# Two-layer trunk: gated recurrence, stick-breaking and dilated attention, final RMS norm

A Trainium2 kernel in Tile, and a series of changes to it. Each change is traced through the code, then its result is given.

The kernel runs two layers over 256 rows of width 1024, then applies a final RMS norm. Each weight chunk arrives by DMA and is split into a rounded part `hi` and a remainder `lo`, and `mm3` sums three products in PSUM to recover precision. In each layer `proj_a` and `proj_b` project `xh` and `xl`; a gated recurrence, `stick_breaking` and two `dilated` calls fill `yh` and `yl`; `out_mm` accumulates the output block and VectorE adds it to `xres`. TensorE does the matmuls and transposes, ScalarE the activations, VectorE most elementwise work, and GpSimd part of a small parameter computation. Tiles come from tagged pools with fixed slot counts, and access tracking orders readers and writers, with a few manual edges fixing the order of interleaved matmuls.

## The inputs

The reference program's inputs, by name, type and shape:

~~~text
x: float32 [1, 256, 1024]
norm_gain: float32 [2, 1024]
w_in: float32 [2, 1024, 3584]
conv_w: float32 [2, 4, 256]
conv_b: float32 [2, 256]
gate_a_w: float32 [2, 4, 64, 64]
gate_a_b: float32 [2, 4, 64]
gate_x_w: float32 [2, 4, 64, 64]
gate_x_b: float32 [2, 4, 64]
lru_lambda: float32 [2, 256]
w_out: float32 [2, 1024, 1024]
final_gain: float32 [1024]
~~~

## The kernel

This version passes the check below.

~~~python
from contextlib import ExitStack
import numpy as np
import concourse.bass as bass
import concourse.tile as tile
from concourse import mybir
from concourse._compat import with_exitstack
F32 = mybir.dt.float32
F32R = mybir.dt.float32r
BF16 = mybir.dt.bfloat16
AF = mybir.ActivationFunctionType
ALU = mybir.AluOpType
P = 128
S = 256
D = 1024
L = 2
NT = S // P
NK = D // P
HD = 64
NHA = 8
NHC = 4
EPS = 1e-6
LRU_C = 8.0
BIG = 1e30
NCH = 18
AHEAD = 2
WST = 5
SCR = 8
C_ID = 0
C_NM = 128
C_CM = 512
C_TRI = 640
C_W = 768
SM_P = 16
SM_W = 512
SHUF = list(range(8, 16)) + list(range(0, 8)) + list(range(16, 32))
CH_AV, CH_CV, CH_BX, CH_BG, CH_AG, CH_CG, CH_CQ, CH_CK, CH_AQ, CH_AK, CH_O = 0, 2, 3, 4, 5, 7, 8, 9, 10, 12, 14
@with_exitstack
def trunk_kernel(ctx: ExitStack, tc: tile.TileContext, x, xt, wpack, prm_d, gatew, gains, consts, rope, out):
    nc = tc.nc
    act, dve, pe, gps = nc.scalar, nc.vector, nc.tensor, nc.gpsimd
    cst = ctx.enter_context(tc.tile_pool(name="cst", bufs=1))
    wst = ctx.enter_context(tc.tile_pool(name="wst", bufs=WST))
    wsp = ctx.enter_context(tc.tile_pool(name="wsp", bufs=4))
    sb = ctx.enter_context(tc.tile_pool(name="sb", bufs=1))
    wk = ctx.enter_context(tc.tile_pool(name="wk", bufs=2))
    pp = ctx.enter_context(tc.tile_pool(name="pp", bufs=4, space=bass.MemoryType.PSUM))
    at = ctx.enter_context(tc.tile_pool(name="at", bufs=1, space=bass.MemoryType.PSUM))
    def psum(pool, tag):
        return pool.tile([P, 512], F32, name=tag, tag=tag)
    def scr(w):
        return wk.tile([P, 512], F32, name="scr", tag="scr", bufs=SCR)[:, 0:w]
    def dep(inst, on):
        tc.add_manual_dep(inst.ins, on.ins.name,
                          mybir.DependencyInfo(mybir.DependencyClass.NoSync, mybir.DependencyReason.DATA))
        return inst
    def table(name):
        return tc.keep_in_program_order(act.preload_act_table_set(name))
    def v2(a, n=2):
        return a.rearrange("p (b t) -> p b t", b=n)
    nl = act.preload_act_table_set("natural_log_exp_and_others")
    xh = sb.tile([P, NK, S], F32R, name="xh", tag="xh")
    xl = sb.tile([P, NK, S], F32R, name="xl", tag="xl")
    def load_chunk(l, c, parts=2, between=None):
        hi = wsp.tile([P, 2048], F32R, name="whi", tag="whi")
        lo = wsp.tile([P, 2048], F32R, name="wlo", tag="wlo")
        w = 2048 // parts
        for i in range(parts):
            if between:
                between(i)
            st = wst.tile([P, 1024], F32, name="st", tag="st")
            nc.sync.dma_start(out=st[:, 0:w], in_=wpack[l, c][:, i * w:(i + 1) * w])
            for j in range(0, w, 512):
                ws, ss = slice(i * w + j, i * w + j + 512), slice(j, j + 512)
                act.activation(hi[:, ws], st[:, ss], AF.Copy)
                dve.tensor_sub(lo[:, ws], st[:, ss], hi[:, ws].bitcast(F32))
        return hi, lo
    def first_x(k):
        xg = scr(S + 1)
        nc.sync.dma_start(out=xg, in_=xt[k])
        g = xg[:, S:S + 1]
        act.activation(xh[:, k, :], xg[:, 0:S], AF.Copy, scale=g)
        dve.scalar_tensor_tensor(xl[:, k, :], xg[:, 0:S], g, xh[:, k, :].bitcast(F32), ALU.mult, ALU.subtract)
    order = [(l, c) for l in range(L) for c in range(NCH)]
    ready = {}
    pending = list(order)
    def weights(l, c, ahead=AHEAD):
        last = order.index((l, c)) + ahead
        while pending and order.index(pending[0]) <= last:
            i = pending.pop(0)
            ready[i] = load_chunk(*i)
        return ready.pop((l, c))
    for i in range(2):
        ready[pending.pop(0)] = load_chunk(0, CH_AV + i, 4, lambda j, i=i: first_x(4 * i + j))
    ready[pending.pop(0)] = load_chunk(0, CH_CV)
    ready[pending.pop(0)] = load_chunk(0, CH_BX)
    xres = cst.tile([P, NT, D], F32, name="xres")
    for t in range(NT):
        nc.sync.dma_start(out=xres[:, t, :], in_=x[t * P:(t + 1) * P, :])
    con = cst.tile([P, C_W], F32, name="con")
    ident = con[:, C_ID:C_ID + P]
    nmask = con[:, C_NM:C_NM + 384]
    nc.sync.dma_start(out=con, in_=consts)
    prm_t = cst.tile([P, L, SM_P], F32, name="prm_t")
    nc.sync.dma_start(out=prm_t, in_=prm_d)
    epst = cst.tile([P, 1], F32, name="epst")
    dve.memset(epst, EPS)
    tiny = cst.tile([P, 1], F32, name="tiny")
    dve.memset(tiny, 1e-19)
    trir = cst.tile([P, 2, P], F32R, name="trir")
    ones = cst.tile([P, P], F32, name="ones")
    dve.memset(ones, 1.0)
    idb = cst.tile([P, P], BF16, name="idb")
    cmb = cst.tile([P, P], BF16, name="cmb")
    def rms_stats(t):
        sq = wk.tile([P, 2], F32, name="sq", tag="sq", bufs=2)
        for i in range(2):
            act.activation(scr(512), xres[:, t, i * 512:(i + 1) * 512], AF.Square, accum_out=sq[:, i:i + 1])
        ss = wk.tile([P, 1], F32, name="ss", tag="ss", bufs=2)
        dve.tensor_add(ss, sq[:, 0:1], sq[:, 1:2])
        ln = wk.tile([P, 1], F32, name="lnv", tag="lnv", bufs=2)
        dep(act.activation(ln, ss, AF.Ln, bias=epst, scale=1.0 / D), nl)
        rstd = wk.tile([P, 1], F32, name="rstd", tag="rstd", bufs=4)
        dep(act.activation(rstd, ln, AF.Exp, scale=-0.5), nl)
        return rstd
    def split_psum(ps, hi, lo):
        act.activation(hi, ps, AF.Copy)
        dve.tensor_sub(lo, ps, hi.bitcast(F32))
    def mm3(ps, lhs, rhs, n, first, last):
        lh, ll = lhs
        rh, rl = rhs
        seq = [(lh, rh), (lh, rl), (ll, rh)]
        for i, (a, b) in enumerate(seq):
            for k in range(n):
                m = pe.matmul(ps, a(k), b(k), start=first and i == 0 and k == 0, stop=last and i == 2 and k == n - 1)
                if i == 0 and k == 0:
                    f = m
        return f, m
    c8 = cst.tile([P, L * 2], F32, name="c8")
    nc8 = cst.tile([P, L * 2], F32, name="nc8")
    def log_sigmoid_lambda():
        lam = prm_t.rearrange("p l (b j) -> p (l b) j", b=2)[:, :, 7:8].rearrange("p b j -> p (b j)")
        def tn(name):
            return wk.tile([P, L * 2], F32, name=name, tag=name, bufs=1)
        lneg, labs, e, d2, sv, s2, acc, lmin = [tn(f"ls{i}") for i in range(8)]
        gps.tensor_scalar(lneg, lam, -1.0, None, ALU.mult)
        dve.tensor_tensor(labs, lam, lneg, ALU.max)
        dep(act.activation(e, labs, AF.Exp, scale=-1.0), nl)
        gps.tensor_scalar(d2, e, 2.0, None, ALU.add)
        dve.reciprocal(d2, d2)
        gps.tensor_mul(sv, e, d2)
        gps.tensor_mul(s2, sv, sv)
        n = 8
        gps.memset(acc, 2.0 / (2 * n + 1))
        for j in range(n - 1, -1, -1):
            gps.tensor_mul(acc, acc, s2)
            gps.tensor_scalar(acc, acc, 2.0 / (2 * j + 1), None, ALU.add)
        gps.tensor_mul(acc, acc, sv)
        dve.tensor_scalar(lmin, lam, 0.0, None, ALU.min)
        gps.tensor_sub(c8, lmin, acc)
        gps.tensor_scalar(c8, c8, LRU_C, None, ALU.mult)
        gps.tensor_scalar(nc8, c8, -1.0, None, ALU.mult)
    rp = cst.tile([P, 2, S], F32, name="rp")
    rp0 = cst.tile([P, 2, S], F32, name="rp0")
    rb = cst.tile([P, S], F32, name="rb")
    gw_t = cst.tile([P, L, SM_W], F32, name="gw_t")
    gn = cst.tile([P, D], F32, name="gn", tag="gn")
    for l in range(L):
        prm = prm_t[:, l, :].rearrange("p (b j) -> p b j", b=2)
        gw = gw_t[:, l, :].rearrange("p (g b c) -> p g b c", g=2, b=2)
        if l > 0:
            xh = sb.tile([P, NK, S], F32R, name="xh", tag="xh")
            xl = sb.tile([P, NK, S], F32R, name="xl", tag="xl")
        yh = sb.tile([P, NK, S], F32R, name="yh", tag="yh")
        yl = sb.tile([P, NK, S], F32R, name="yl", tag="yl")
        def proj_a(ps, w, t, kb, nk, cw, first, last):
            v = [a.rearrange("p (k c) -> p k c", c=cw) for a in w]
            ts_ = slice(t * P, t * P + P)
            return mm3(ps, [lambda k, a=a: a[:, kb + k, ts_] for a in (xh, xl)],
                       [lambda k, a=a: a[:, k, :] for a in v], nk, first, last)
        def proj_b(c):
            ps = psum(pp, "pp")
            v = [a.rearrange("p (k c) -> p k c", c=256) for a in weights(l, c)]
            prev = None
            for b in range(2):
                f, m = mm3(ps[:, b * 256:(b + 1) * 256],
                           [lambda k, a=a: a[:, k, b * P:(b + 1) * P] for a in v],
                           [lambda k, a=a: a[:, k, :] for a in (xh, xl)], NK, True, True)
                if prev is not None:
                    dep(f, prev)
                prev = m
            return ps
        def rows(ps, b=2):
            return v2(ps, b), rb.rearrange("p (o t) -> p o t", o=1).broadcast_to([P, b, S])
        if l == 0:
            av_w = [weights(l, CH_AV + i, 0) for i in range(2)]
        else:
            for t in range(NT):
                rstd = rms_stats(t)
                for half in range(2):
                    xn = scr(512)
                    cs = slice(half * 512, half * 512 + 512)
                    dve.scalar_tensor_tensor(xn, xres[:, t, cs], rstd, gn[:, cs], ALU.mult, ALU.mult)
                    tp = at.tile([P, 512], F32, name="tr", tag="tr", bufs=1)
                    for j in range(4):
                        pe.transpose(tp[:, j * P:(j + 1) * P], xn[:, j * P:(j + 1) * P], ident)
                    ks = slice(half * 4, half * 4 + 4)
                    split_psum(tp.rearrange("p (k c) -> p k c", k=4),
                               xh[:, ks, t * P:(t + 1) * P], xl[:, ks, t * P:(t + 1) * P])
            av_w = [weights(l, CH_AV + i) for i in range(2)]
        av_ps = [psum(pp, "pp") for _ in range(NT)]
        if l == 0:
            for i in range(2):
                for k in range(4):
                    for t in range(NT):
                        v = [a.rearrange("p (k c) -> p k c", c=512)[:, k:k + 1, :].rearrange("p k c -> p (k c)")
                             for a in av_w[i]]
                        proj_a(av_ps[t], v, t, 4 * i + k, 1, 512, i + k == 0, i + k == 4)
            cv_w = weights(l, CH_CV, 0)
        else:
            for i in range(2):
                proj_a(av_ps[0], av_w[i], 0, 4 * i, 4, 512, i == 0, i == 1)
            cv_w = weights(l, CH_CV)
        cv_ps = psum(pp, "pp")
        _, m = proj_a(cv_ps[:, 0:256], cv_w, 0, 0, 8, 256, True, True)
        if l > 0:
            for i in range(2):
                proj_a(av_ps[1], av_w[i], 1, 4 * i, 4, 512, i == 0, i == 1)
        f, _ = proj_a(cv_ps[:, 256:512], cv_w, 1, 0, 8, 256, True, True)
        dep(f, m)
        if l == 0:
            rstd0 = [rms_stats(t) for t in range(NT)]
            rb_ps = at.tile([P, 512], F32, name="y", tag="y", bufs=1)
            for t in range(NT):
                dg = scr(P)
                dve.tensor_scalar(dg, ident, rstd0[t], None, ALU.mult)
                pe.matmul(rb_ps[:, t * P:(t + 1) * P], ones, dg, start=True, stop=True)
            dve.tensor_copy(rb, rb_ps[:, 0:S])
        va = sb.tile([P, NT, 512], F32, name="va", tag="va")
        vc = sb.tile([P, NT, 256], F32, name="vc", tag="vc")
        for t in range(NT):
            sc = rstd0[t] if l == 0 else 1.0
            act.activation(va[:, t, :], av_ps[t], AF.Copy, scale=sc)
            act.activation(vc[:, t, :], cv_ps[:, t * 256:(t + 1) * 256], AF.Copy, scale=sc)
        def scaled(dst, ps, sc=1.0):
            if l == 0:
                a, b = rows(ps)
                dve.scalar_tensor_tensor(dst, a, sc, b, ALU.mult, ALU.mult)
            else:
                act.activation(dst, v2(ps), AF.Copy, scale=sc)
        bx_ps = proj_b(CH_BX)
        bxp = sb.tile([P, 2, 259], F32, name="bxp", tag="bxp")
        dve.memset(bxp[:, :, 0:3], 0.0)
        scaled(bxp[:, :, 3:259], bx_ps)
        xc = sb.tile([P, 2, S], F32, name="xc", tag="xc")
        for b in range(2):
            dve.tensor_scalar(xc[:, b, :], bxp[:, b, 3:259], prm[:, b, 3:4], prm[:, b, 4:5], ALU.mult, ALU.add)
            for j in (2, 1, 0):
                dve.scalar_tensor_tensor(xc[:, b, :], bxp[:, b, j:j + 256], prm[:, b, j:j + 1], xc[:, b, :],
                                         ALU.mult, ALU.add)
        if l == 0:
            nc.sync.dma_start(out=gw_t, in_=gatew)
            nc.sync.dma_start(out=rp, in_=rope)
            log_sigmoid_lambda()
            for i in range(2):
                dve.tensor_mul(rp0[:, i, :], rp[:, i, :], rb)
            dve.tensor_copy(idb, ident)
            dve.tensor_copy(trir[:, 0, :], con[:, C_TRI:C_TRI + P])
            dve.tensor_scalar(trir[:, 1, :], ones, -1.0, None, ALU.mult)
            dve.tensor_copy(cmb, con[:, C_CM:C_CM + P])
        sig = table("sigmoid_and_others")
        rt = sb.tile([P, 2, S], F32, name="rt", tag="rt")
        it = sb.tile([P, 2, S], F32, name="it", tag="it")
        th = sb.tile([P, 2, S], F32, name="th", tag="th")
        for g, dst in ((0, rt), (1, it)):
            ps = at.tile([P, 512], F32, name="s", tag="s", bufs=2)
            for b in range(2):
                pe.matmul(ps[:, b * 256:(b + 1) * 256], gw[:, g, b, :], xc[:, b, :], start=True, stop=True)
                dep(act.activation(dst[:, b, :], ps[:, b * 256:(b + 1) * 256], AF.Sigmoid,
                                   bias=prm[:, b, 5 + g:6 + g]), sig)
        for b in range(2):
            o = 2 * l + b
            dep(act.activation(th[:, b, :], rt[:, b, :], AF.Tanh, scale=nc8[:, o:o + 1]), sig)
        def silu(dst, ps):
            sg = v2(scr(512))
            src = v2(ps)
            if l == 0:
                src = v2(scr(512))
                scaled(src, ps)
            dep(act.activation(sg, src, AF.Sigmoid), sig)
            dve.tensor_mul(dst, src, sg)
        bg = sb.tile([P, 2, S], F32, name="bg", tag="bg")
        ag = sb.tile([P, 4, S], F32, name="ag", tag="ag")
        cg = sb.tile([P, 2, S], F32, name="cg", tag="cg")
        silu(bg, proj_b(CH_BG))
        for i in range(2):
            silu(ag[:, 2 * i:2 * i + 2, :], proj_b(CH_AG + i))
        silu(cg, proj_b(CH_CG))
        nl = table("natural_log_exp_and_others")
        def expo(*a, **k):
            return dep(act.activation(*a, **k), nl)
        av = sb.tile([P, 2, S], F32, name="av", tag="av")
        for b in range(2):
            o = 2 * l + b
            expo(av[:, b, :], rt[:, b, :], AF.Exp, scale=c8[:, o:o + 1])
        dve.tensor_mul(it, it, xc)
        a2 = v2(scr(512))
        dve.tensor_mul(a2, av, av)
        dve.scalar_tensor_tensor(a2, a2, 1.0, th, ALU.add, ALU.mult)
        expo(th, a2, AF.Ln, bias=tiny)
        expo(th, th, AF.Exp, scale=0.5)
        dve.tensor_mul(it, it, th)
        for b in range(2):
            dve.tensor_tensor_scan(rt[:, b, :], av[:, b, :], it[:, b, :], 0.0, ALU.mult, ALU.add)
        def emit_y(src, gate, k0, n):
            dst = v2(scr(n * S), n)
            dve.tensor_mul(dst, src, gate)
            act.activation(yh[:, k0:k0 + n, :], dst, AF.Copy)
            dve.tensor_sub(yl[:, k0:k0 + n, :], dst, yh[:, k0:k0 + n, :].bitcast(F32))
        emit_y(rt, bg, 0, 2)
        def pipeline(first, second, pairs):
            first(pairs[0])
            for i, p in enumerate(pairs):
                if i + 1 < len(pairs):
                    first(pairs[i + 1])
                second(p)
        def head(h):
            return slice((h % 2) * HD, (h % 2) * HD + HD), h // 2, slice(h * HD, (h + 1) * HD)
        def values(ya, vt, wts, p, c):
            prev = []
            for s0, ws, os in ((0, slice(0, 256), slice(c, c + 256)), (1, slice(256, 384), slice(c + 128, c + 256))):
                for i, h in enumerate(p):
                    hr, _, hs = head(h)
                    m = pe.matmul(ya[hr, os], vt[:, s0, hs], wts[i][:, ws], start=s0 == 0, stop=s0 == 1)
                    if len(prev) > 1:
                        dep(m, prev[-2])
                    prev.append(m)
            return prev
        qc = sb.tile([P, 2, S], F32, name="qc", tag="qc")
        kc = sb.tile([P, 2, S], F32, name="kc", tag="kc")
        scaled(qc, proj_b(CH_CQ), 0.125)
        scaled(kc, proj_b(CH_CK))
        def stick_breaking():
            st = {}
            def score(p):
                zs = [at.tile([P, 512], F32, name="z", tag="tr" if h == 2 else "s", bufs=1 if h == 2 else 2) for h in p]
                z0 = []
                for z, h in zip(zs, p):
                    hr, hb, _ = head(h)
                    z0.append(pe.matmul(z[:, 0:256], kc[hr, hb, 0:128], qc[hr, hb, :], start=True, stop=True))
                for z, h, m in zip(zs, p, z0):
                    hr, hb, _ = head(h)
                    dep(pe.matmul(z[:, 256:384], kc[hr, hb, 128:256], qc[hr, hb, 128:256],
                                  start=False, stop=True, skip_group_check=True), m)
                for z, h in zip(zs, p):
                    for c in (0, 256):
                        pe.matmul(z[:, c:c + 128], idb, cmb, start=False, stop=True, skip_group_check=True)
                    e = scr(384)
                    act.activation(e, z[:, 0:384], AF.Abs)
                    expo(e, e, AF.Exp, scale=-1.0)
                    expo(e, e, AF.Ln, bias=1.0)
                    sp = scr(384)
                    dve.scalar_tensor_tensor(sp, z[:, 0:384], 0.0, e, ALU.max, ALU.add)
                    sh = wk.tile([P, 384], F32R, name="sh", tag="sh", bufs=3)
                    sl = wk.tile([P, 384], F32R, name="sl", tag="sl", bufs=3)
                    dve.tensor_copy(sh, sp)
                    dve.tensor_sub(sl, sp, sh.bitcast(F32))
                    st[h] = z, sh, sl
            def weigh(p):
                if p[0] == 0:
                    st["y"] = at.tile([P, 512], F32, name="y", tag="y", bufs=1)
                wts = []
                for h in p:
                    z, sh, sl = st[h]
                    for sv in (sh, sl):
                        pe.matmul(z[:, 128:256], trir[:, 1, :], sv[:, 256:384], start=False, stop=True,
                                  skip_group_check=True)
                        pe.matmul(z[:, 0:384], trir[:, 0, :], sv, start=False, stop=True, skip_group_check=True)
                    wt = scr(384)
                    expo(wt, z[:, 0:384], AF.Exp)
                    wts.append(wt)
                f = values(st["y"], vc, wts, p, p[0] // 2 * 256)
                if "m" in st:
                    for i in range(2):
                        dep(f[i], st["m"][2 + i])
                st["m"] = f
            score((0, 1))
            score((2,))
            weigh((0, 1))
            score((3,))
            weigh((2, 3))
            emit_y(v2(st["y"]), cg, 2, 2)
        def rotate(ps, dst):
            tab = rp0 if l == 0 else rp
            cc, ss = [tab[:, i:i + 1, :].broadcast_to([P, 2, S]) for i in range(2)]
            sw = scr(512)
            dve.stream_shuffle(sw, ps, SHUF)
            dve.tensor_mul(dst, v2(ps), cc)
            dve.tensor_mul(v2(sw), v2(sw), ss)
            dve.tensor_add(dst, dst, v2(sw))
        halves = ((0, slice(0, 128)), (1, slice(128, 384)))
        def dilated(h0):
            st = {}
            def score(p):
                sps = [at.tile([P, 512], F32, name="s", tag="s", bufs=2) for _ in p]
                for t, cs in halves:
                    for s_ps, h in zip(sps, p):
                        hr, hb, _ = head(h)
                        pe.matmul(s_ps[:, cs], qT[hr, hb, t * P:(t + 1) * P], kT[hr, hb, 0:(t + 1) * P],
                                  start=True, stop=True)
                for s_ps, h in zip(sps, p):
                    xs = scr(384)
                    pr = scr(384)
                    mn = wk.tile([P, 2], F32, name="mn", tag="mn", bufs=4)
                    den = wk.tile([P, 2], F32, name="den", tag="den", bufs=4)
                    for t, cs in halves:
                        dve.tensor_tensor_reduce(xs[:, cs], s_ps[:, cs], nmask[:, cs], -0.125, 3e38,
                                                 ALU.add, ALU.min, mn[:, t:t + 1])
                        expo(pr[:, cs], xs[:, cs], AF.Exp, bias=mn[:, t:t + 1], scale=-1.0,
                             accum_out=den[:, t:t + 1])
                    dve.reciprocal(den, den)
                    for t, cs in halves:
                        dve.tensor_scalar(pr[:, cs], pr[:, cs], den[:, t:t + 1], None, ALU.mult)
                    st[h] = pr
            def weigh(p):
                if p[0] == h0:
                    st["y"] = at.tile([P, 512], F32, name="y", tag="y", bufs=1)
                wts = []
                for h in p:
                    pt = at.tile([P, 512], F32, name="tr", tag="tr", bufs=1)
                    for j in range(3):
                        pe.transpose(pt[:, j * P:(j + 1) * P], st[h][:, j * P:(j + 1) * P], ident)
                    pts = scr(384)
                    act.activation(pts, pt[:, 0:384], AF.Copy)
                    wts.append(pts)
                f = values(st["y"], va, wts, p, (p[0] - h0) // 2 * 256)
                if "m" in st:
                    for i in range(2):
                        dep(f[i], st["m"][2 + i])
                st["m"] = f
            pipeline(score, weigh, [(h0, h0 + 1), (h0 + 2, h0 + 3)])
            emit_y(v2(st["y"]), ag[:, h0 // 2:h0 // 2 + 2, :], 4 + h0 // 2, 2)
        qT = sb.tile([P, 4, S], F32, name="qT", tag="qT")
        kT = sb.tile([P, 4, S], F32, name="kT", tag="kT")
        stick_breaking()
        for i in range(2):
            rotate(proj_b(CH_AQ + i), qT[:, 2 * i:2 * i + 2, :])
            rotate(proj_b(CH_AK + i), kT[:, 2 * i:2 * i + 2, :])
            dilated(4 * i)
        def out_mm(ps, w, t, half, first, last):
            v = [a.rearrange("p (k c) -> p k c", c=512) for a in w]
            ts_ = slice(t * P, t * P + P)
            mm3(ps, [lambda k, a=a: a[:, 4 * half + k, ts_] for a in (yh, yl)],
                [lambda k, a=a: a[:, k, :] for a in v], 4, first, last)
        o_ps = [[psum(pp, "pp") for _ in range(2)] for _ in range(NT)]
        for n2 in range(2):
            w = weights(l, CH_O + n2)
            for t in range(NT):
                out_mm(o_ps[t][n2], w, t, 0, True, False)
        if l > 0:
            gf = cst.tile([P, D], F32, name="gf", tag="gn")
        nc.sync.dma_start(out=gn if l == 0 else gf, in_=gains[l:l + 1, :].broadcast_to([P, D]))
        ow = [weights(l, CH_O + 2 + n2) for n2 in range(2)]
        for t in range(NT):
            for n2 in range(2):
                cs = slice(n2 * 512, n2 * 512 + 512)
                out_mm(o_ps[t][n2], ow[n2], t, 1, False, True)
                dve.tensor_add(xres[:, t, cs], o_ps[t][n2], xres[:, t, cs])
    for t in range(NT):
        rstd = rms_stats(t)
        for half in range(2):
            cs = slice(half * 512, half * 512 + 512)
            ot = scr(512)
            dve.tensor_mul(ot, xres[:, t, cs], gf[:, cs])
            if half == 0:
                dve.tensor_scalar(ot, ot, rstd, None, ALU.mult)
            else:
                act.activation(ot, ot, AF.Copy, scale=rstd)
            nc.sync.dma_start(out=out[t * P:(t + 1) * P, cs], in_=ot)
def _shape_constants():
    f = np.float32
    con = np.zeros((P, C_W), f)
    con[:, C_ID:C_ID + P] = np.eye(P, dtype=f)
    nm = np.full((P, 384), -8 * BIG, f)
    for t0, c0, n in ((0, 0, 128), (128, 128, 256)):
        d = (t0 + np.arange(P))[:, None] - np.arange(n)[None, :]
        c = (d <= 128).astype(int) + (d % 4 == 0) + (d % 16 == 0)
        c = np.where(d >= 0, c, 0)
        nm[:, c0:c0 + n] = np.where(c > 0, 8 * np.log(np.maximum(c, 1).astype(np.float64)), -8 * BIG)
    con[:, C_NM:C_NM + 384] = nm
    i = np.arange(P)
    con[:, C_CM:C_CM + P] = np.where(i[:, None] < i[None, :], 0.0, -BIG)
    con[:, C_TRI:C_TRI + P] = np.where(i[:, None] >= i[None, :], -1.0, 0.0)
    return con
def _rope_table():
    f = np.float32
    pos = np.arange(S, dtype=f)
    inv = f(500000.0) ** (-np.arange(0, 16, 2, dtype=f) / f(16))
    ang = (pos[:, None] * inv[None, :]).astype(f)
    cos, sin = np.cos(ang).T, np.sin(ang).T
    tab = np.zeros((P, 2, S), f)
    tab[:, 0] = 1.0
    for h in range(2):
        r = h * HD
        tab[r:r + 8, 0] = tab[r + 8:r + 16, 0] = cos
        tab[r:r + 8, 1] = -sin
        tab[r + 8:r + 16, 1] = sin
    return tab
def _pack_weights(w_in, w_out):
    wp = np.empty((L, NCH, P, 2048), np.float32)
    narrow = ((CH_CV, 3072), (CH_BX, 2048), (CH_BG, 2304), (CH_AG, 1536), (CH_AG + 1, 1792), (CH_CG, 3328),
              (CH_CQ, 2560), (CH_CK, 2816), (CH_AQ, 0), (CH_AQ + 1, 256), (CH_AK, 512), (CH_AK + 1, 768))
    yk = (4, 5, 6, 7, 0, 1, 2, 3)
    for l in range(L):
        wi = w_in[l].reshape(NK, P, 3584)
        for h in range(2):
            wp[l, CH_AV + h] = wi[4 * h:4 * h + 4, :, 1024:1536].transpose(1, 0, 2).reshape(P, 2048)
        for c, col in narrow:
            wp[l, c] = wi[:, :, col:col + 256].transpose(1, 0, 2).reshape(P, 2048)
        wo = w_out[l].reshape(NK, P, D)
        for h in range(2):
            for n in range(2):
                blk = np.stack([wo[k, :, n * 512:n * 512 + 512] for k in yk[4 * h:4 * h + 4]])
                wp[l, CH_O + 2 * h + n] = blk.transpose(1, 0, 2).reshape(P, 2048)
    return wp
def _pack_small(conv_w, conv_b, gate_a_w, gate_a_b, gate_x_w, gate_x_b, lru_lambda):
    pr = np.zeros((P, L, SM_P), np.float32)
    gw = np.zeros((P, L, SM_W), np.float32)
    for l in range(L):
        for b in range(2):
            r = slice(b * P, b * P + P)
            o = 8 * b
            pr[:, l, o:o + 4] = conv_w[l][:, r].T
            pr[:, l, o + 4] = conv_b[l][r]
            pr[:, l, o + 5] = gate_a_b[l].reshape(-1)[r]
            pr[:, l, o + 6] = gate_x_b[l].reshape(-1)[r]
            pr[:, l, o + 7] = lru_lambda[l][r]
            for g, w in enumerate((gate_a_w, gate_x_w)):
                c = (g * 2 + b) * P
                for j in range(2):
                    gw[j * HD:(j + 1) * HD, l, c + j * HD:c + (j + 1) * HD] = w[l, 2 * b + j]
    return pr, gw
def _arrays(x, norm_gain, w_in, conv_w, conv_b, gate_a_w, gate_a_b, gate_x_w, gate_x_b,
            lru_lambda, w_out, final_gain):
    x, norm_gain, w_in, conv_w, conv_b, gate_a_w, gate_a_b, gate_x_w, gate_x_b, lru_lambda, w_out, final_gain = [
        np.asarray(a) for a in (x, norm_gain, w_in, conv_w, conv_b, gate_a_w, gate_a_b, gate_x_w, gate_x_b,
                                lru_lambda, w_out, final_gain)]
    x2 = x.reshape(S, D)
    pr, gw = _pack_small(conv_w, conv_b, gate_a_w, gate_a_b, gate_x_w, gate_x_b, lru_lambda)
    return {
        "x_in": np.ascontiguousarray(x2),
        "x_t": np.concatenate([x2.T.reshape(NK, P, S), norm_gain[0].reshape(NK, P, 1)], 2),
        "w_pack": _pack_weights(w_in, w_out),
        "prm": pr,
        "gate_w": gw,
        "gains": np.concatenate([norm_gain[1:], final_gain[None]], 0),
        "consts": _shape_constants(),
        "rope": _rope_table(),
    }
def kernel(x, norm_gain, w_in, conv_w, conv_b, gate_a_w, gate_a_b, gate_x_w, gate_x_b,
           lru_lambda, w_out, final_gain):
    import concourse.bacc as bacc
    from concourse.bass_utils import run_bass_kernel_spmd
    arrays = _arrays(x, norm_gain, w_in, conv_w, conv_b, gate_a_w, gate_a_b, gate_x_w, gate_x_b,
                     lru_lambda, w_out, final_gain)
    nc = bacc.Bacc("TRN2", target_bir_lowering=False, num_devices=1)
    args = [nc.dram_tensor(n, a.shape, F32, kind="ExternalInput").ap() for n, a in arrays.items()]
    args.append(nc.dram_tensor("out", (S, D), F32, kind="ExternalOutput").ap())
    with tile.TileContext(nc) as tc:
        trunk_kernel(tc, *args)
    r = run_bass_kernel_spmd(nc, [arrays], core_ids=[0])
    return r.results[0]["out"].reshape(1, S, D)
~~~

## The check

Each version is built for the chip and then run in the instruction-level simulator with its race detector on. The run must end, and the outputs must be finite and agree with the reference within bounds. A version can fail by a data race (a PSUM bank conflict among them), a semaphore race, a deadlock, NaN or inf, wrong values, a read of memory that it has not written, or a refusal by the build. The simulator fills memory that was never written with NaN and refuses most reads of bytes that still belong to an earlier tile. Tile gives a tile its slot at its first write; tiles of one tag take their slots in the order in which the code first writes them, while other ready work may be reordered; a deadlock over slots is found when the kernel is built.

## Change 1, to the kernel above

~~~diff
--- before.py
+++ after.py
@@ -111,12 +111,15 @@
     dve.memset(ones, 1.0)
     idb = cst.tile([P, P], BF16, name="idb")
     cmb = cst.tile([P, P], BF16, name="cmb")
-    def rms_stats(t):
-        sq = wk.tile([P, 2], F32, name="sq", tag="sq", bufs=2)
-        for i in range(2):
-            act.activation(scr(512), xres[:, t, i * 512:(i + 1) * 512], AF.Square, accum_out=sq[:, i:i + 1])
+    def rms_stats(t, parts=((0, 512), (512, 512))):
+        n = len(parts)
+        sq = wk.tile([P, 3], F32, name="sq", tag="sq", bufs=2)
+        for i, (c, w) in enumerate(parts):
+            act.activation(scr(w), xres[:, t, c:c + w], AF.Square, accum_out=sq[:, i:i + 1])
         ss = wk.tile([P, 1], F32, name="ss", tag="ss", bufs=2)
         dve.tensor_add(ss, sq[:, 0:1], sq[:, 1:2])
+        if n == 3:
+            dve.tensor_add(ss, ss, sq[:, 2:3])
         ln = wk.tile([P, 1], F32, name="lnv", tag="lnv", bufs=2)
         dep(act.activation(ln, ss, AF.Ln, bias=epst, scale=1.0 / D), nl)
         rstd = wk.tile([P, 1], F32, name="rstd", tag="rstd", bufs=4)
@@ -125,13 +128,14 @@
     def split_psum(ps, hi, lo):
         act.activation(hi, ps, AF.Copy)
         dve.tensor_sub(lo, ps, hi.bitcast(F32))
-    def mm3(ps, lhs, rhs, n, first, last):
+    def mm3(ps, lhs, rhs, n, first, last, skip=False):
         lh, ll = lhs
         rh, rl = rhs
         seq = [(lh, rh), (lh, rl), (ll, rh)]
         for i, (a, b) in enumerate(seq):
             for k in range(n):
-                m = pe.matmul(ps, a(k), b(k), start=first and i == 0 and k == 0, stop=last and i == 2 and k == n - 1)
+                m = pe.matmul(ps, a(k), b(k), start=first and i == 0 and k == 0, stop=last and i == 2 and k == n - 1,
+                              skip_group_check=skip)
                 if i == 0 and k == 0:
                     f = m
         return f, m
@@ -446,16 +450,16 @@
             rotate(proj_b(CH_AQ + i), qT[:, 2 * i:2 * i + 2, :])
             rotate(proj_b(CH_AK + i), kT[:, 2 * i:2 * i + 2, :])
             dilated(4 * i)
-        def out_mm(ps, w, t, half, first, last):
+        def out_mm(ps, w, t, half, first, last, cols=slice(0, 512), skip=False):
             v = [a.rearrange("p (k c) -> p k c", c=512) for a in w]
             ts_ = slice(t * P, t * P + P)
             mm3(ps, [lambda k, a=a: a[:, 4 * half + k, ts_] for a in (yh, yl)],
-                [lambda k, a=a: a[:, k, :] for a in v], 4, first, last)
+                [lambda k, a=a: a[:, k, cols] for a in v], 4, first, last, skip)
         o_ps = [[psum(pp, "pp") for _ in range(2)] for _ in range(NT)]
         for n2 in range(2):
             w = weights(l, CH_O + n2)
             for t in range(NT):
-                out_mm(o_ps[t][n2], w, t, 0, True, False)
+                out_mm(o_ps[t][n2], w, t, 0, True, l == L - 1 and t == NT - 1 and n2 == 1)
         if l > 0:
             gf = cst.tile([P, D], F32, name="gf", tag="gn")
         nc.sync.dma_start(out=gn if l == 0 else gf, in_=gains[l:l + 1, :].broadcast_to([P, D]))
@@ -463,10 +467,17 @@
         for t in range(NT):
             for n2 in range(2):
                 cs = slice(n2 * 512, n2 * 512 + 512)
-                out_mm(o_ps[t][n2], ow[n2], t, 1, False, True)
-                dve.tensor_add(xres[:, t, cs], o_ps[t][n2], xres[:, t, cs])
+                if l == L - 1 and t == NT - 1 and n2 == 1:
+                    for h in range(2):
+                        hs = slice(h * 256, h * 256 + 256)
+                        out_mm(o_ps[t][n2][:, hs], ow[n2], t, 1, False, True, hs, True)
+                        xs_ = slice(512 + h * 256, 768 + h * 256)
+                        dve.tensor_add(xres[:, t, xs_], o_ps[t][n2][:, hs], xres[:, t, xs_])
+                else:
+                    out_mm(o_ps[t][n2], ow[n2], t, 1, False, True)
+                    dve.tensor_add(xres[:, t, cs], o_ps[t][n2], xres[:, t, cs])
     for t in range(NT):
-        rstd = rms_stats(t)
+        rstd = rms_stats(t, ((0, 512), (512, 256), (768, 256)) if t == NT - 1 else ((0, 512), (512, 512)))
         for half in range(2):
             cs = slice(half * 512, half * 512 + 512)
             ot = scr(512)
~~~

The last output block of the last layer is finished and added to `xres` in two 256-column halves, and `rms_stats` for that row tile sums three parts instead of two. Two things are to be checked: whether each half's `out_mm` accumulates onto the partial sums already in `o_ps[1][1]`, and whether the three `sq` columns are all written and cover every column of `xres` once.

In layer 1, the first-half `out_mm` for `o_ps[1][1]` runs 3 x 4 = 12 matmuls over 512 columns. The first has `start=True`, and the new last argument gives the twelfth `stop=True`, so that group is opened and closed. Each later half runs 12 matmuls on 256 columns with `start=False` and `skip_group_check=True`. The Trainium skill's page "PSUM — Partial Sum Buffer" states that a matmul not marked first adds where the written bit is set, and that a first-marked matmul clears the bits of its whole bank on the 32-partition quadrants that it writes. All 512 columns were set, no matmul of either half is first-marked, and the tile keeps its `pp` slot, one whole bank, until its last reader, so both halves add. Each `dve.tensor_add` reads its own finished half, and access tracking serializes it against the other half's matmuls in that bank.

For `t == NT - 1` the final `rms_stats` receives `((0, 512), (512, 256), (768, 256))`. The loop writes `sq` columns 0, 1 and 2; `ss` sums 0 and 1, and `n == 3` adds 2. The parts meet at 512 and 768 and end at 1024, so every column counts once.

Verdict: it passes the check.

Result: the version passed the check.

## Change 2, to the kernel above

~~~diff
--- before.py
+++ after.py
@@ -167,9 +167,6 @@
     for l in range(L):
         prm = prm_t[:, l, :].rearrange("p (b j) -> p b j", b=2)
         gw = gw_t[:, l, :].rearrange("p (g b c) -> p g b c", g=2, b=2)
-        if l > 0:
-            xh = sb.tile([P, NK, S], F32R, name="xh", tag="xh")
-            xl = sb.tile([P, NK, S], F32R, name="xl", tag="xl")
         yh = sb.tile([P, NK, S], F32R, name="yh", tag="yh")
         yl = sb.tile([P, NK, S], F32R, name="yl", tag="yl")
         def proj_a(ps, w, t, kb, nk, cw, first, last):
@@ -268,9 +265,9 @@
             dve.tensor_scalar(trir[:, 1, :], ones, -1.0, None, ALU.mult)
             dve.tensor_copy(cmb, con[:, C_CM:C_CM + P])
         sig = table("sigmoid_and_others")
-        rt = sb.tile([P, 2, S], F32, name="rt", tag="rt")
-        it = sb.tile([P, 2, S], F32, name="it", tag="it")
-        th = sb.tile([P, 2, S], F32, name="th", tag="th")
+        big = [sb.tile([P, 4, S], F32, name="big", tag="big", bufs=2) for _ in range(2)]
+        rt, it = big[0][:, 0:2, :], big[0][:, 2:4, :]
+        th, av = big[1][:, 0:2, :], big[1][:, 2:4, :]
         for g, dst in ((0, rt), (1, it)):
             ps = at.tile([P, 512], F32, name="s", tag="s", bufs=2)
             for b in range(2):
@@ -298,7 +295,6 @@
         nl = table("natural_log_exp_and_others")
         def expo(*a, **k):
             return dep(act.activation(*a, **k), nl)
-        av = sb.tile([P, 2, S], F32, name="av", tag="av")
         for b in range(2):
             o = 2 * l + b
             expo(av[:, b, :], rt[:, b, :], AF.Exp, scale=c8[:, o:o + 1])
~~~

Layer 1 now reuses layer 0's `xh` and `xl` tiles, and `rt`, `it`, `th` and `av` become halves of two tiles under tag `big`. Two things are to be checked: whether layer 1's `split_psum` writes to `xh` and `xl` follow layer 0's last `proj_b` reads, and whether both `big` slots are released by layer 0 before layer 1 first writes them.

Layer 0 reads `xh` and `xl` in `proj_a` and in eleven `proj_b` calls, the last being `proj_b(CH_AK + i)` with `i` = 1. That result goes through `rotate` into `kT[:, 2:4, :]`, is read by `dilated(4)`, and reaches `yh[:, 6:8, :]` through `emit_y`. The second `out_mm` half reads blocks 4 to 7 of `yh`, and its sums go into `xres`. Layer 1's `rms_stats` and `xn` read `xres`, and `split_psum` writes what comes from `xn`. The chain, together with the tracked write-after-read on one tile, puts every layer 0 read first. The four `split_psum` calls then rewrite all 8 x 256 columns before `proj_a` reads them.

Tag `big` has two slots and each layer makes two tiles, first written by the Sigmoid into `rt` and the Tanh into `th`. In layer 0 the last reader of `it` and `av` is `dve.tensor_tensor_scan`, of `th` the `dve.tensor_mul(it, it, th)` before it, and of `rt` the multiply in `emit_y(rt, bg, 0, 2)`. That multiply feeds `yh[:, 0:2, :]`, hence `xres`, hence layer 1's gates. Both slots are free by then.

Verdict: it passes the check.

Result: the version passed the check.

## Change 3, on top of change 1

~~~diff
--- before.py
+++ after.py
@@ -346,7 +346,7 @@
         def stick_breaking():
             st = {}
             def score(p):
-                zs = [at.tile([P, 512], F32, name="z", tag="tr" if h == 2 else "s", bufs=1 if h == 2 else 2) for h in p]
+                zs = [at.tile([P, 512], F32, name="s", tag="s", bufs=2) for _ in p]
                 z0 = []
                 for z, h in zip(zs, p):
                     hr, hb, _ = head(h)
@@ -364,8 +364,8 @@
                     expo(e, e, AF.Ln, bias=1.0)
                     sp = scr(384)
                     dve.scalar_tensor_tensor(sp, z[:, 0:384], 0.0, e, ALU.max, ALU.add)
-                    sh = wk.tile([P, 384], F32R, name="sh", tag="sh", bufs=3)
-                    sl = wk.tile([P, 384], F32R, name="sl", tag="sl", bufs=3)
+                    sh = wk.tile([P, 384], F32R, name="sh", tag="sh")
+                    sl = wk.tile([P, 384], F32R, name="sl", tag="sl")
                     dve.tensor_copy(sh, sp)
                     dve.tensor_sub(sl, sp, sh.bitcast(F32))
                     st[h] = z, sh, sl
~~~

All score tiles in `stick_breaking` now use the two slots of tag `s`, and `sh` and `sl` drop from three slots to two. Two things are to be checked: whether head 2's `z` gets an `s` slot without waiting on work whose `scr` tiles come later in tag order, and whether `sh` and `sl` slots free for head 2 without a circular wait.

`score((0, 1))` fills `z` for heads 0 and 1, which take both slots of tag `s`. Head 2's `z` is a third `s` tile, first written by the matmul on `z[:, 0:256]` in `score((2,))`. A slot returns only after the last reader of an earlier `z`, which is `expo(wt, z[:, 0:384], AF.Exp)` in `weigh((0, 1))`.

That activation first writes `wt = scr(384)`. Tag `scr` is first written in code order: `e` and `sp` for heads 0, 1 and 2, then the two `wt` tiles. So `wt` of head 0 stands behind `e` of head 2, whatever number of the eight slots is free. `act.activation(e, z[:, 0:384], AF.Abs)` writes that `e` and reads head 2's `z`. The circle closes: `z` of head 2 waits for `wt` of head 0, which waits for `e` of head 2, which waits for `z` of head 2.

The `sh` and `sl` place adds no circle: the four `trir` matmuls that free a head's pair write a `z` already held and take no `scr` slot. The build stops on tag `s`.

Verdict: it deadlocks.

Result: the version deadlocked.

~~~text
DeadlockException: Deadlock detected!
Tile gf_2976 (needed by I-2977, InstDMACopy from kernel.py::465) is waiting for a slot of tag 'gn' of pool 'cst' (bufs=1); all of that tag's slots are held by gn_197.
Tile s_939 (needed by I-940, InstMatmult from kernel.py::353) is waiting for a slot of tag 's' (without tag= or offset=, a tile's tag is its name) of pool 'at' (bufs=2); all of that tag's slots are held by s_909, s_910.
Tile pp_1464 (needed by I-1482, InstMatmult from kernel.py::137) is waiting for a slot of tag 'pp' (without tag= or offset=, a tile's tag is its name) of pool 'pp' (bufs=4); all of that tag's slots are held by pp_1006, pp_1074, pp_1249, pp_1303.
[cut]
~~~

## Change 4, to the kernel above

~~~diff
--- before.py
+++ after.py
@@ -439,8 +439,7 @@
                 st["m"] = f
             pipeline(score, weigh, [(h0, h0 + 1), (h0 + 2, h0 + 3)])
             emit_y(v2(st["y"]), ag[:, h0 // 2:h0 // 2 + 2, :], 4 + h0 // 2, 2)
-        qT = sb.tile([P, 4, S], F32, name="qT", tag="qT")
-        kT = sb.tile([P, 4, S], F32, name="kT", tag="kT")
+        qT, kT = [sb.tile([P, 4, S], F32, name="big", tag="big", bufs=2) for _ in range(2)]
         stick_breaking()
         for i in range(2):
             rotate(proj_b(CH_AQ + i), qT[:, 2 * i:2 * i + 2, :])
~~~

`qT` and `kT` are now allocated as two tiles of one shared tag, `big`, with two slots, instead of under a tag each. Two things are to be checked: whether `qT` and `kT` of one layer hold distinct slots through both `dilated` calls, and whether layer 1's first `rotate` writes wait until layer 0's `score` matmuls have finished reading those slots.

In each layer the first write to `qT` is the `dve.tensor_mul(dst, v2(ps), cc)` of `rotate(proj_b(CH_AQ + i), ...)` with `i` = 0, and the first to `kT` is the same line in the following `rotate`. Tag `big` has two slots, so the two tiles take one each. The pass `i` = 1 writes blocks 2 and 3 of these same tiles, and `dilated(4)` reads them for heads 4 to 7, so neither tile is released between the two `dilated` calls. Two live tiles on two slots stay distinct. Each is 4 x 256 floats, 4 KiB per partition, so the tag takes 8 KiB.

A third `big` tile is layer 1's `qT`. Its slot comes free once all the layer 0 `score` matmuls, up to those for heads 6 and 7, have read `qT` and `kT`. Those scores lead through `pr`, `pts` and `values` to `emit_y`, then to `yh`, `out_mm` and `xres`. Layer 1's `rms_stats` reads `xres`, and its `proj_b` results descend from that. The slot wait therefore points only at work that precedes layer 1's `rotate`, and no circle forms.

Verdict: it passes the check.

Result: the version passed the check.

## Change 5, to the kernel above

~~~diff
--- before.py
+++ after.py
@@ -360,8 +360,8 @@
                     expo(e, e, AF.Ln, bias=1.0)
                     sp = scr(384)
                     dve.scalar_tensor_tensor(sp, z[:, 0:384], 0.0, e, ALU.max, ALU.add)
-                    sh = wk.tile([P, 384], F32R, name="sh", tag="sh", bufs=3)
-                    sl = wk.tile([P, 384], F32R, name="sl", tag="sl", bufs=3)
+                    sh = wk.tile([P, 384], F32R, name="sh", tag="sh")
+                    sl = wk.tile([P, 384], F32R, name="sl", tag="sl")
                     dve.tensor_copy(sh, sp)
                     dve.tensor_sub(sl, sp, sh.bitcast(F32))
                     st[h] = z, sh, sl
~~~

The `sh` and `sl` tiles in `stick_breaking` fall back from three slots to the pool's default of two. Two things are to be checked: whether the `weigh((0, 1))` matmuls that free head 0's `sh` and `sl` can run before head 2's are written, and whether the `scr` tiles held meanwhile leave slots for every tile ordered ahead of that release.

Head 0's `sh` and `sl` are read by four `trir` matmuls in `weigh((0, 1))`, and `sh` also by the split itself. Those matmuls write `z` of head 0, which already holds an `s` slot, after Abs and `dve.scalar_tensor_tensor` have read it. They need nothing of head 2 and no new slot, and ready work may be reordered ahead of head 2's waiting copy. Once they finish, the first `sh` and `sl` slots pass to head 2. Head 3 takes head 1's pair, which the next four `trir` matmuls free.

Tag `scr` has eight slots, and its order here is `e` and `sp` for heads 0, 1 and 2, then two `wt`. The release needs only `e` and `sp` of head 0. Heads 0 and 1 fill both `sh` and `sl` slots at once, so their `e` and `sp` are released without `weigh`. Head 2's `z` sits in tag `tr`, so its `e` and `sp` can be written, and only `sp` waits, for matmuls that use no `scr` slot. Even all six score tiles held together leave two slots, one for each `wt`.

Verdict: it passes the check.

Result: the version passed the check.

## Change 6, on top of change 2

~~~diff
--- before.py
+++ after.py
@@ -167,6 +167,9 @@
     for l in range(L):
         prm = prm_t[:, l, :].rearrange("p (b j) -> p b j", b=2)
         gw = gw_t[:, l, :].rearrange("p (g b c) -> p g b c", g=2, b=2)
+        if l > 0:
+            xh = sb.tile([P, NK, S], F32R, name="xh", tag="xh")
+            xl = sb.tile([P, NK, S], F32R, name="xl", tag="xl")
         yh = sb.tile([P, NK, S], F32R, name="yh", tag="yh")
         yl = sb.tile([P, NK, S], F32R, name="yl", tag="yl")
         def proj_a(ps, w, t, kb, nk, cw, first, last):
~~~

Layer 1 again allocates its own `xh` and `xl` under the single-slot tags, while `rt`, `it`, `th` and `av` stay in the `big` tiles. Two things are to be checked: whether layer 0's `xh` and `xl` are released by reads that can all finish before layer 1's first `split_psum`, and whether layer 1's `proj_a` and `proj_b` read only written parts of the new tiles.

Layer 0's `xh` and `xl` hold the only slots of their tags. After `first_x`, their readers are the layer 0 `proj_a` matmuls, which lead to `va` and `vc`, and eleven `proj_b` calls, from `CH_BX` to `CH_AK + 1`. Their results reach `yh` through `emit_y`: blocks 0 and 1 from the recurrence, 2 and 3 from `stick_breaking`, 4 to 7 from the two `dilated` calls. The two `out_mm` halves between them read all eight blocks before `xres` is updated. Layer 1's `rms_stats` reads `xres`, and the first `split_psum` writes the new tiles from it. Every read that holds the slots is an ancestor of that write, so the wait ends.

The new tiles are [P, 8, 256]. `split_psum` runs for `t` = 0, 1 and `half` = 0, 1, writing blocks 0 to 3 or 4 to 7 over 128 columns: four calls that cover 8 x 256. `proj_a` reads `a[:, kb + k, ts_]` with `kb + k` from 0 to 7, and `proj_b` reads `a[:, k, :]` for `NK` = 8 blocks. Both look up the rebound names `xh` and `xl`, and their reads are tracked after those writes, so no unwritten byte is read.

Verdict: it passes the check.

Result: the version passed the check.
